# A change to a kernel

A Trainium2 kernel in Tile. Each change is traced through the code before it is run; then its result is given, and at the end why.

## The inputs

From the reference program:

~~~python
D_MODEL = 1024
BATCH = 1
SEQ = 2048
DEPTH = 1
CTX_LEN = 256
GRID_W = 64
EPS = 1e-6
NEG_INF = -1e30
GDN_HEADS = 4
GDN_DK = 128
GDN_DV = 128
GDN_QKV = GDN_HEADS * (2 * GDN_DK + GDN_DV)
GDN_WIDTH = GDN_HEADS * GDN_DV
SHORT_CONV = 5
CHUNK = 64
ATT_HEADS = 8
ATT_KV_HEADS = 2
ATT_GROUP = ATT_HEADS // ATT_KV_HEADS
ATT_HD = 64
ATT_WIDTH = ATT_HEADS * ATT_HD
ATT_KV_WIDTH = ATT_KV_HEADS * ATT_HD
WINDOW = 128
ATT_BLOCK = 128
ROPE_BASE = 10000.0
AXIS_DIM = ATT_HD // 2
STATE_SIZES = (GDN_QKV, 2 * GDN_HEADS, 2 * GDN_HEADS, ATT_KV_WIDTH, ATT_KV_WIDTH)
REST_SIZES = (GDN_WIDTH, ATT_WIDTH, ATT_WIDTH, D_MODEL, D_MODEL)
N_STATE = GDN_QKV + 4 * GDN_HEADS + 2 * ATT_KV_WIDTH
N_IN = N_STATE + GDN_WIDTH + 2 * ATT_WIDTH + 2 * D_MODEL
kernel_name = 'hybrid_gdn_swa_prefix_dit'
_drawn_inputs = setup_inputs
def setup_inputs(seed: int = 0) -> dict:
    key = jax.random.key(seed)
    ks = jax.random.split(key, 18)
    f32 = jnp.float32
    def nrm(k, shape, s):
        return jax.random.normal(k, shape, f32) * s
    x = nrm(ks[0], (BATCH, SEQ, D_MODEL), 1.0)
    c = nrm(ks[1], (BATCH, D_MODEL), 1.0)
    ctx = nrm(ks[2], (BATCH, CTX_LEN, D_MODEL), 1.0)
    c_ctx = nrm(ks[3], (D_MODEL,), 1.0)
    norm_w = 1.0 + nrm(ks[4], (DEPTH, D_MODEL), 0.02)
    w_mod = nrm(ks[5], (DEPTH, D_MODEL, 3 * D_MODEL), 0.5 * D_MODEL ** -0.5)
    b_mod = nrm(ks[6], (DEPTH, 3 * D_MODEL), 0.01)
    w_in = nrm(ks[7], (DEPTH, D_MODEL, N_IN), D_MODEL ** -0.5)
    conv_w = nrm(ks[8], (DEPTH, SHORT_CONV, GDN_QKV), SHORT_CONV ** -0.5)
    a_log = jnp.log(jax.random.uniform(ks[9], (DEPTH, 2, GDN_HEADS), f32, 1.0, 16.0))
    dt = jnp.exp(jax.random.uniform(ks[10], (DEPTH, 2, GDN_HEADS), f32, math.log(1e-3), math.log(1e-1)))
    dt_bias = dt + jnp.log(-jnp.expm1(-dt))
    gdn_norm_w = 1.0 + nrm(ks[11], (DEPTH, GDN_DV), 0.02)
    q_norm_w = 1.0 + nrm(ks[12], (DEPTH, ATT_HD), 0.02)
    k_norm_w = 1.0 + nrm(ks[13], (DEPTH, ATT_HD), 0.02)
    sink = nrm(ks[14], (DEPTH, ATT_HEADS), 0.5)
    w_proj_a = nrm(ks[15], (DEPTH, GDN_WIDTH, D_MODEL), GDN_WIDTH ** -0.5)
    w_proj_b = nrm(ks[16], (DEPTH, ATT_WIDTH, D_MODEL), ATT_WIDTH ** -0.5)
    w_out = nrm(ks[17], (DEPTH, D_MODEL, D_MODEL), D_MODEL ** -0.5)
    return {'x': x, 'c': c, 'ctx': ctx, 'c_ctx': c_ctx, 'norm_w': norm_w, 'w_mod': w_mod,
            'b_mod': b_mod, 'w_in': w_in, 'conv_w': conv_w, 'a_log': a_log, 'dt_bias': dt_bias,
            'gdn_norm_w': gdn_norm_w, 'q_norm_w': q_norm_w, 'k_norm_w': k_norm_w, 'sink': sink,
            'w_proj_a': w_proj_a, 'w_proj_b': w_proj_b, 'w_out': w_out}
def setup_inputs(seed=0):
    import zlib
    import numpy as np
    out = dict(_drawn_inputs(seed))
    spreads = {}
    factors = {'ctx': 7.737,
     'c_ctx': 3.769,
     'norm_w': 8.0,
     'b_mod': 8.0,
     'a_log': 3.843,
     'gdn_norm_w': 8.0,
     'q_norm_w': 8.0,
     'k_norm_w': 8.0,
     'sink': 8.0}
    for name, (base, spread) in spreads.items():
        noise = np.random.default_rng([zlib.crc32(name.encode()), seed]).standard_normal(out[name].shape)
        drawn = base * np.exp(spread * noise) if base else spread * noise
        out[name] = jnp.asarray(drawn.astype(out[name].dtype))
    for name, factor in factors.items():
        out[name] = (out[name] * factor).astype(out[name].dtype)
    return out
~~~

## The kernel

This version passes the check below. Parts that the changes do not touch are left out, as marked.

~~~python
from contextlib import ExitStack, nullcontext
import numpy as np
import concourse.bass as bass
import concourse.tile as tile
from concourse import mybir
F32 = mybir.dt.float32
F32R = mybir.dt.float32r
BF16 = mybir.dt.bfloat16
AF = mybir.ActivationFunctionType
ALU = mybir.AluOpType
AX = mybir.AxisListType
PSUM = bass.MemoryType.PSUM
DRAM = bass.MemoryType.DRAM
L, LC, D = 2048, 256, 1024
KT = D // 128
NB, NCB = L // 128, LC // 128
NC = NB + NCB
H = 4
EPS = 1e-6
C_ST, C_QB = 1536, 2320
C_ZA, C_ZB, C_GA, C_GB = 1808, 2832, 3344, 4368
NST = 272
VB, SB, KB = 1, 1, 1
def f32(ap):
    return ap.bitcast(F32)
def hybrid(tc, ins, out, dbg=None, upto=9):
    nc = tc.nc
    V, S, G, T = nc.vector, nc.scalar, nc.gpsimd, nc.tensor
    ctx = ExitStack()
    with ctx:
        _hybrid(ctx, tc, nc, V, S, G, T, ins, out, dbg, upto)
def _hybrid(ctx, tc, nc, V, S, G, T, ins, out, dbg, upto):
    dma = nc.sync.dma_start
    adma = nc.scalar.dma_start
    dram = ctx.enter_context(tc.tile_pool(name="dram", bufs=1, space=DRAM))
    cst = ctx.enter_context(tc.tile_pool(name="cst", bufs=1))
    pers = ctx.enter_context(tc.tile_pool(name="pers", bufs=1))
    def dscr(name, shape, dt=F32):
        return dram.tile(shape, dt, name=name)
    def mem(tag):
        if dbg is not None:
            print("MEM", tag, tile.free_sbuf_bytes_per_partition(tc))
    def dump(name, t):
        if dbg is not None and name in dbg:
            dma(dbg[name], t)
    ident = cst.tile([128, 128], F32, name="ident")
    dma(ident, ins["k_mats"][0])
    identr = cst.tile([128, 128], F32R, name="identr")
    V.tensor_copy(identr, ident)
    w_in = ins["w_in"][0]
    expo = cst.tile([128, 2], F32, name="expo")
    V.memset(expo[:, 0:1], -0.5)
    V.memset(expo[:, 1:2], 0.5)
    def rsq(o, x, j=0):
        G.tensor_tensor(o, x, expo[:, j:j + 1].to_broadcast(list(x.shape)), op=ALU.pow)
    modA = pers.tile([128, KT, 2], F32, name="modA")
    modB = pers.tile([128, KT, 2], F32, name="modB")
    silc = pers.tile([128, KT, 2], F32, name="silc")
    bg = pers.tile([128, NC, 16], F32, name="bg")
    al = pers.tile([128, 8], F32, name="al")
    dtb = pers.tile([128, 8], F32, name="dtb")
    rstd = pers.tile([128, NC], F32, name="rstd")
    beta = pers.tile([128, NC, 8], F32, name="beta")
    g = pers.tile([128, NC, 8], F32, name="g")
    ghi = pers.tile([128, NC, 8], F32R, name="ghi")
    glo = pers.tile([128, NC, 8], F32R, name="glo")
    many = lambda nm, n, shape: [dscr(f"{nm}{i}", shape) for i in range(n)]
    Ksp = dscr("Ksp", [2, 2, 128, NC * 128])
    Vsp = dscr("Vsp", [NC, 128, 2, 128])
# ... lines 70 to 92 left out
    def hpool(name, groups):
        p = tc.tile_pool(name=name, bufs=1, side="right", reuse_waits="tile")
        hpools.append(p)
        p_ = p.__enter__()
        for gi in groups:
            n = LC if gi == 4 else 512
            hh[gi] = p_.tile([128, KT, n], F32R, name=f"hh{gi}", tag=f"hh{gi}")
            hl[gi] = p_.tile([128, KT, n], F32R, name=f"hl{gi}", tag=f"hl{gi}")
        return p_
    hh, hl = {}, {}
    hA = hpool("hA", [0, 1])
    hpool("hB", [2])
    pst = {"left": None, "right": None, "n": 0}
    def psum_phase(side, **banks):
        if pst[side]:
            pst[side][0].__exit__(None, None, None)
            pst[side] = None
        if banks:
            pst["n"] += 1
            pool = tc.tile_pool(name=f"ps{pst['n']}", bufs=1, space=PSUM, side=side, reuse_waits="tile")
            pst[side] = (pool, pool.__enter__(), banks)
            for tag, n in banks.items():
                pst[side][1].tile([128, 1024 if tag == "sc" else 512], F32, name=f"{tag}_", tag=tag, bufs=n)
    def psum(tag, shape, dt=F32, name=None):
        _, p, banks = pst["left" if tag in pst["left"][2] else "right"]
        return p.tile(shape, dt, name=name or tag, tag=tag, bufs=banks[tag])
    def acc(shape, dt=F32, name="acc"):
        return psum("acc", shape, dt, name)
    psum_phase("left", acc=3)
    psum_phase("right", hps=4, kt=1)
    def hsrc(c):
        if c < NCB:
            return hh[4][:, :, c * 128:c * 128 + 128], hl[4][:, :, c * 128:c * 128 + 128]
        b = c - NCB
        o = (b % 4) * 128
        return hh[b // 4][:, :, o:o + 128], hl[b // 4][:, :, o:o + 128]
    def scalars1():
# ... lines 130 to 133 left out
        V.tensor_scalar(beta, beta, 1.0, None, op0=ALU.add)
        V.reciprocal(beta, beta)
        buf = py.tile([128, 516], F32, name="spb", tag="y", bufs=4)
# ... lines 137 to 139 left out
        S.activation(e, e, AF.Exp, scale=-1.0)
        V.tensor_scalar(d, e, 2.0, None, op0=ALU.add)
        V.reciprocal(d, d)
        V.tensor_tensor(e, e, d, op=ALU.mult)
        V.tensor_tensor(d, e, e, op=ALU.mult)
        p = py.tile([128, 512], F32, name="spp", tag="cacc")[:, 0:144].rearrange("p (c n) -> p c n", n=8)
# ... lines 146 to 149 left out
        V.tensor_tensor(p, p, e, op=ALU.mult)
        V.tensor_scalar(xx, xx, 0.0, None, op0=ALU.max)
        V.scalar_tensor_tensor(p, p, 2.0, xx, op0=ALU.mult, op1=ALU.add)
        V.tensor_tensor(g, p, al.unsqueeze(1).to_broadcast(sh), op=ALU.mult)
        V.tensor_copy(ghi, g)
        V.tensor_tensor(glo, g, f32(ghi), op=ALU.subtract)
    def decays(pool, matr, c, le, ge):
        dps = psum("gps", [128, H, 128], name="dps")
        n = 0
        for d, m in ((0, le), (1, ge)):
            for gx in (ghi, glo):
                gm = (pool.tile([128, H, 128], F32R, name="gm", bufs=2) if n < 2 else pb.tile([128, H, 128], F32R, name="gm", tag="dtl", bufs=1) if n == 2 else pb.tile([128, H, 128], F32R, name="gm", tag="st"))
# ... lines 162 to 169 left out
        dt = pb.tile([128, H, 128], F32, name="dt", tag="o")
        S.activation(dt, dps, AF.Exp)
        adma(Dsp[c], dt)
    def mod_gate(pool, ones):
        for n in range(2):
            cs_ = slice(2 * D + n * 512, 2 * D + n * 512 + 512)
            gacc = pool.tile([128, 512], F32, name="gacc", bufs=1)
            for k in range(KT):
                wm = pool.tile([128, 512], F32, name="wmg", bufs=2)
# ... lines 179 to 183 left out
            yield
            gsum = psum(f"gd{n}", [1, 512], name=f"gsum{n}")
            T.matmul(gsum, lhsT=ones[:, 0:1], rhs=gacc, start=True, stop=True)
            grow = ev.tile([1, 512], F32, name="grow", tag="rt")
# ... lines 188 to 192 left out
    def weights(src, kt, by_act=False):
        wh = wq.tile([128, KT, 128], F32R, name="wh")
        wl = wq.tile([128, KT, 128], F32R, name="wl")
        for k in range(0, kt, 4):
            wr = wq.tile([128, 4, 128], F32, name="wr", bufs=2)
            dma(wr, src[k * 128:(k + 4) * 128].rearrange("(k p) c -> p k c", p=128))
            if by_act:
                S.copy(wh[:, k:k + 4], wr)
            else:
                G.tensor_scalar(wh[:, k:k + 4], wr, 1.0, 1.0, op0=ALU.mult, op1=ALU.mult)
            V.tensor_tensor(wl[:, k:k + 4], wr, f32(wh[:, k:k + 4]), op=ALU.subtract)
        return wh, wl
    ORDER = [8, 9, 10, 11, 4, 5, 6, 7]
    if True:
        px_ = tc.tile_pool(name="p0x", bufs=4, reuse_waits="tile")
        px = px_.__enter__()
        pm_ = tc.tile_pool(name="p0m", bufs=1, side="right", reuse_waits="tile")
        pm = pm_.__enter__()
        rows = pm.tile([40, 128], F32, name="rows")
        for r, n, src in ((0, 8, ins["c"]), (8, 8, ins["c_ctx"].rearrange("(o n) -> o n", o=1)),
                          (16, 8, ins["norm_w"]), (24, 16, ins["b_mod"][:, 0:2 * D])):
            dma(rows[r:r + n], src.rearrange("o (k p) -> (o k) p", p=128))
        cols = psum("kt", [128, 40], name="cols")
        T.transpose(cols, rows, ident[0:40, 0:40])
        craw = pm.tile([128, 40], F32, name="craw")
        V.tensor_copy(craw, cols)
        cc_ = craw[:, 0:16].rearrange("p (c k) -> p k c", c=2)
        nw, bm = craw[:, 16:24], craw[:, 24:40]
        ct = pm.tile([128, KT, 2], F32, name="ct")
        S.activation(ct, cc_, AF.Tanh, scale=0.5)
        V.scalar_tensor_tensor(ct, ct, 1.0, cc_, op0=ALU.add, op1=ALU.mult)
        V.tensor_scalar(silc, ct, 0.5, None, op0=ALU.mult)
        sil4 = pm.tile([128, KT, 4], F32R, name="sil4")
        V.tensor_copy(sil4[:, :, 0:2], silc)
        V.tensor_tensor(sil4[:, :, 2:4], silc, f32(sil4[:, :, 0:2]), op=ALU.subtract)
        sel = pm.tile([4, 2], F32, name="sel")
        V.tensor_tensor(sel, ident[0:4, 0:2], ident[0:4, 2:4], op=ALU.add)
        def load_x(c):
            xt = px.tile([128, D], F32, name="xt")
            src = ins["ctx"][0, c * 128:(c + 1) * 128] if c < NCB else ins["x"][0, (c - NCB) * 128:(c - NCB + 1) * 128]
            dma(xt, src)
            return xt
        def norm_x(c, xt):
            ss = px.tile([128, 2], F32, name="ss")
            for j in range(2):
                junk = px.tile([128, 512], BF16, name="junk", bufs=1)
# ... lines 239 to 241 left out
                else:
                    junk2 = px.tile([128, 512], BF16, name="junk2", bufs=1)
# ... lines 244 to 250 left out
        modT = pm.tile([128, 16, 2], F32, name="modT")
        for j in range(2):
            mps = [psum("acc" if n == 0 else "hps", [4, 512], name=f"mps{n}") for n in range(2)]
            for k in range(KT):
                wm = pm.tile([128, D], F32, name="wm", bufs=7)
                wm_dma = dma(wm, ins["w_mod"][0, k * 128:(k + 1) * 128, j * D:j * D + D])
                wmh = pm.tile([128, D], F32R, name="wmh", bufs=2)
                wml = pm.tile([128, D], F32R, name="wml", bufs=2)
                S.copy(wmh, wm)
                V.tensor_tensor(wml, wm, f32(wmh), op=ALU.subtract)
                for w in (wmh, wml):
                    for n in range(2):
# ... lines 263 to 268 left out
            mrow = pm.tile([4, D], F32, name="mrow", tag="wm", bufs=7)
            for n in range(2):
                (V.tensor_copy if n % 2 else S.copy)(mrow[:, n * 512:n * 512 + 512], mps[n])
            mtp = psum("kt", [128, 8, 2], name="mtp")
            for i in range(8):
                T.matmul(mtp[:, i], lhsT=mrow[:, i * 128:i * 128 + 128], rhs=sel, start=True, stop=True)
# ... lines 275 to 280 left out
        def make_h(xts, hi, lo, cc):
            n = len(xts) * 128
            for k in range(0, KT, 2):
                h32 = px.tile([128, 2, 256], F32, name="h32", bufs=2)
                for i in range(2):
                    ps = psum("hps", [128, 512])
                    for j, xt in enumerate(xts):
                        T.transpose(ps[:, j * 128:(j + 1) * 128], xt[:, (k + i) * 128:(k + i + 1) * 128], ident)
                    S.activation(h32[:, i, :n], ps[:, :n], AF.Identity, scale=modA[:, k + i, cc:cc + 1],
                                 bias=modB[:, k + i, cc:cc + 1])
                G.tensor_scalar(hi[:, k:k + 2], h32[:, :, :n], 1.0, 1.0, op0=ALU.mult, op1=ALU.mult)
                V.tensor_tensor(lo[:, k:k + 2], h32[:, :, :n], f32(hi[:, k:k + 2]), op=ALU.subtract)
# ... lines 293 to 295 left out
        pa_ = tc.tile_pool(name="p1a", bufs=2, side="right", reuse_waits="tile")
        pa = pa_.__enter__()
        pw_ = tc.tile_pool(name="p1w", bufs=1, side="right", reuse_waits="tile")
        pw = pw_.__enter__()
        make_h(pre, hh[4], hl[4], 1)
        def tm_weights(col, n):
            wh = pw.tile([128, KT, NST], F32R, name="wh", tag="wh")
            wl = pw.tile([128, KT, NST], F32R, name="wl", tag="wl")
            for k in range(KT):
                wr = pw.tile([128, NST], F32, name="wr", tag="wr", bufs=3)
                dma(wr[:, :n], w_in[k * 128:(k + 1) * 128, col:col + n])
                S.copy(wh[:, k, :n], wr[:, :n])
                V.tensor_tensor(wl[:, k, :n], wr[:, :n], f32(wh[:, k, :n]), op=ALU.subtract)
            return wh[:, :, :n], wl[:, :, :n]
        def tm_dense(c, wh, wl, n):
            ps = acc([128, 512], name="tmps")
            xh, xl = hsrc(c)
            for k in range(KT):
                T.matmul(ps[:, :n], lhsT=xh[:, k], rhs=wh[:, k], start=k == 0, stop=False)
                T.matmul(ps[:, :n], lhsT=xl[:, k], rhs=wh[:, k], start=False, stop=False)
                T.matmul(ps[:, :n], lhsT=xh[:, k], rhs=wl[:, k], start=False, stop=k == KT - 1)
            return ps[:, :n]
# ... lines 318 to 322 left out
        def norm_w(pool, nm):
            wn = pool.tile([128, 2, 64], F32, name="wn", bufs=1)
            with tc.issue_after(wm_dma.ins):
                dma(wn[:, 0], ins[nm].to_broadcast([128, 64]))
            x, y = (wn[:, j].rearrange("p (a h f) -> p a h f", a=2, h=2) for j in range(2))
            G.tensor_copy(y[:, :, 0], x[:, :, 1])
            G.tensor_copy(y[:, :, 1], x[:, :, 0])
            return wn
        wn = norm_w(pa, "k_norm_w")
        def qk_norm_rope(pool, bufs, ps, nh, c, wn):
            ps = ps.rearrange("p (h d) -> p h d", d=64)
            sq = pool.tile([128, 4, 64], F32, name="sq", tag="sq", bufs=bufs)
            S.activation(sq[:, :nh], ps, AF.Square)
            ss = pool.tile([128, 4], F32, name="ssn", bufs=bufs)
# ... lines 337 to 339 left out
            xn = pool.tile([128, 4, 64], F32, name="xn", bufs=bufs)[:, :nh]
# ... lines 341 to 345 left out
            cw = pool.tile([128, 2, 64], F32, name="cw", bufs=bufs)
# ... lines 347 to 349 left out
            t2 = pool.tile([128, 4, 64], F32, name="t2", tag="sq", bufs=bufs)[:, :nh]
# ... lines 351 to 358 left out
        def state_pair(c, pss):
            vst = pa.tile([128, 2, 2, 2, 64], F32R, name="vst", bufs=VB)
            sq = pa.tile([128, 4, 64], F32, name="sq", bufs=SB)
# ... lines 362 to 368 left out
            ss = pa.tile([128, 4], F32, name="ssn")
# ... lines 370 to 372 left out
            xn = pa.tile([128, 4, 64], F32, name="xn", bufs=SB)
# ... lines 374 to 379 left out
            else:
                cw = pa.tile([128, 2, 2, 64], F32, name="cw")
# ... lines 382 to 384 left out
                t2 = pa.tile([128, 4, 64], F32, name="t2", tag="sq", bufs=SB)
# ... lines 386 to 394 left out
            kh = pa.tile([128, 4, 2, 2, 64], F32R, name="kh", bufs=KB)
# ... lines 396 to 398 left out
            ks = pa.tile([128, 2, 2, 2, 128], F32, name="ks", bufs=KB)
# ... lines 400 to 407 left out
        def q_block(pool, c, hv, ps, wn):
            y = qk_norm_rope(pool, 2, ps, 4, c, wn)
            qh = pb.tile([128, 4, 2, 64], F32R, name="qh", tag="st")
            S.copy(qh[:, :, 0], y)
            V.tensor_tensor(qh[:, :, 1], y, f32(qh[:, :, 0]), op=ALU.subtract)
            kt = psum("zt", [128, 4, 128], F32R)
            for h in range(4):
                T.transpose(kt[:, h], qh[:, h].rearrange("p x d -> p (x d)"), identr)
            qs = pb.tile([128, 4, 128], F32, name="qs", tag="o")
            S.copy(qs, f32(kt))
            adma(Qsp[c - NCB, :, hv * 4:hv * 4 + 4], qs)
        mem("p1a")
        state_pair(0, [tm_dense(c, wh, wl, NST) for c in range(NCB)])
        for gi in range(8):
# ... lines 422 to 429 left out
            if gi == 7:
                px_.__exit__(None, None, None)
                wq_ = tc.tile_pool(name="wts", bufs=2, reuse_waits="tile")
# ... lines 433 to 439 left out
    pers2_ = tc.tile_pool(name="pers2", bufs=1)
    pers2 = pers2_.__enter__()
    mats = pers2.tile([128, 5, 128], F32, name="mats")
    dma(mats, ins["k_mats"][1:6].rearrange("m p c -> p m c"))
    le, ge, gt, lt, ones = (mats[:, j] for j in range(5))
    br = pers2.tile([128, NC, 8], F32, name="br")
    brs = pers2.tile([128, NC, 8], F32, name="brs")
    npre = pers2.tile([128, NC, 8], F32, name="npre")
    suf = pers2.tile([128, NC, 8], F32, name="suf")
    tot = pers2.tile([128, NC, 8], F32, name="tot")
    ssk = pers2.tile([128, NC, H], F32, name="ssk")
    rk2 = pers2.tile([128, NC, H], F32, name="rk2")
    rin = pers2.tile([128, NC, H], F32, name="rin")
    alpha = pers2.tile([128, NB, H], F32, name="alpha")
    cw = pers2.tile([128, 12, 5], F32, name="cw")
    def fm_dense(ps, w, xh, xl, kt=KT):
        wh, wl = w
        for k in range(kt):
            T.matmul(ps, lhsT=wh[:, k], rhs=xh[:, k], start=k == 0, stop=False)
            T.matmul(ps, lhsT=wh[:, k], rhs=xl[:, k], start=False, stop=False)
            T.matmul(ps, lhsT=wl[:, k], rhs=xh[:, k], start=False, stop=k == kt - 1)
    def scalars2(pool):
# ... lines 462 to 470 left out
        V.tensor_tensor(brs, br, suf, op=ALU.mult)
        for j in range(2):
            ps = psum("zt", [72, 128])
            T.transpose(ps, br[:, j * 9:j * 9 + 9].rearrange("p c d -> p (c d)"), ident)
            bt = pool.tile([72, 128], F32, name="bt", tag="st")
# ... lines 476 to 478 left out
    ev_ = tc.tile_pool(name="ev", bufs=2, reuse_waits="tile")
    ev = ev_.__enter__()
    py_ = tc.tile_pool(name="p1y", bufs=2, reuse_waits="tile")
    py = py_.__enter__()
    pb_ = tc.tile_pool(name="p1b", bufs=2, reuse_waits="tile")
# ... lines 484 to 487 left out
    def conv(y, m, n):
        a = py.tile([128, 512], F32, name="cacc")[:, :n]
        S.activation(a, y[:, 0:n], AF.Copy, scale=cw[:, m, 0:1])
        for t in range(1, 5):
            V.scalar_tensor_tensor(a, y[:, t:t + n], cw[:, m, t:t + 1], a, op0=ALU.mult, op1=ALU.add)
        S.activation(y[:, 0:n], a, AF.Tanh, scale=0.5)
        last_conv[0] = V.scalar_tensor_tensor(a, y[:, 0:n], 1.0, a, op0=ALU.add, op1=ALU.mult)
        return a
    def decay_of(h, c0, nn):
        dt = pb.tile([128, 4, 128], F32, name="dtl", bufs=1)[:, :nn]
        dma(dt, Dsp[c0:c0 + nn, :, h].rearrange("c p i -> p c i"))
        return dt
    def spill_blocks(d, t, c0, nn, h):
        for b in range(2):
            r = slice(b * 64, b * 64 + 64)
            dma(Nsp[d][c0:c0 + nn, h, b].rearrange("c r i -> r c i"), t[r, :, r])
        dma(offsp[d][c0:c0 + nn, :, h].rearrange("c r i -> r c i"), t[64:128, :, 0:64])
    def finish(m, z, c0, n):
# ... lines 506 to 510 left out
        if m < 4:
            dma(qTsp[h, :, b0 * 128:b0 * 128 + n], z)
            kT = pb.tile([128, 4, 128], F32, name="kTl", tag="st")
# ... lines 514 to 519 left out
        if m < 8:
            dt = decay_of(h, c0, nn)
            for j in range(nn):
                junk = pb.tile([128, 128], BF16, name="junk", bufs=1)
# ... lines 524 to 528 left out
            p = pb.tile([128, 4, 128], F32, name="p", tag="o")[:, :nn]
# ... lines 530 to 534 left out
        if m >= 4:
            st = pb.tile([128, 4, 128], F32, name="st")[:, :nn]
            S.copy(st, ps[:, :nn])
            spill((ksp if m < 8 else vsp)[c0:c0 + nn, :, h], st)
        if 4 <= m < 8:
# ... lines 540 to 542 left out
            pt = pb.tile([128, 4, 128], F32, name="pt", tag="o")[:, :nn]
            S.copy(pt, pps[:, :nn])
            spill_blocks(0, pt, c0, nn, h)
    def qkv(order, after, w=None, beside=()):
        w = w or weights(w_in[:, order[0] * 128:order[0] * 128 + 128], KT)
        beside = iter(beside)
        for mi, m in enumerate(order):
# ... lines 550 to 552 left out
            for si, (xh, xl, c0, n) in enumerate(segs):
                ps = acc([128, 512], name="lps")[:, :n]
                fm_dense(ps, w, xh, xl)
                y = py.tile([128, 516], F32, name="y", bufs=4)
# ... lines 557 to 589 left out
    dc_ = tc.tile_pool(name="decay", bufs=1, side="right", reuse_waits="tile")
    dc = dc_.__enter__()
    def all_decays():
        matr = ev.tile([128, 4, 128], F32R, name="matr", tag="rt")[:, 0:2]
        V.tensor_copy(matr, mats[:, 2:4])
        scalars1()
        for c in range(NC):
            decays(dc, matr, c, le, ge)
            yield
# ... lines 599 to 603 left out
    def q_pass(pool):
        wn = norm_w(pool, "q_norm_w")
        for hv in range(2):
            wh = pool.tile([128, KT, 256], F32R, name="qwh", bufs=1)
            wl = pool.tile([128, KT, 256], F32R, name="qwl", bufs=1)
            col = C_QB + hv * 256
            for k in range(0, KT, 2):
                wr = wq.tile([128, 2, 256], F32, name="wrq", tag="wr")
# ... lines 612 to 618 left out
    with tc.tile_pool(name="q_pass", bufs=2, side="right", reuse_waits="tile") as pq:
        jobs = q_pass(pq)
        qkv([0, 1, 2, 3], None, None, jobs)
        for _ in jobs:
            pass
    bs_ = tc.tile_pool(name="base", bufs=1, side="right", reuse_waits="tile")
    bs = bs_.__enter__()
    def runs(chunks):
        out = []
        for i, c in enumerate(chunks):
            if out and c == out[-1][1] + out[-1][2]:
                out[-1][2] += 1
            else:
                out.append([i, c, 1])
        return out
    def base(si, npool, pool, fr, bk):
        n = 8 * len(fr)
        h1 = max(32, n)
        N = npool.tile([128, 64, 64], F32, name="N")
        nb = npool.tile([128, 64], F32, name="nb")
# ... lines 639 to 653 left out
        A = N[0:h1 + n]
        for m in range(1, 63):
            tmp = pool.tile([128, 1376], F32, name="btmp")
# ... lines 657 to 662 left out
        for q in range(4):
            r, w = slice(q * 16, q * 16 + 16), 64 - q * 16
            G.affine_select(A[:, r, q * 16:], A[:, r, q * 16:], pattern=[[1, 16], [-1, w]], base=0,
                            channel_multiplier=0, compare_op=ALU.is_gt, fill=0.0)
        V.memset(A.rearrange("p r c -> p (r c)")[:, ::65], 1.0)
        for d, chunks in ((0, fr), (1, bk)):
            p0 = d * h1
            dma(Xset[d][si].rearrange("c h b r j -> (c h b) (r j)"), N[p0:p0 + n].rearrange("p r j -> p (r j)"))
            for ci, c in enumerate(chunks):
                Xsp[d][c] = Xset[d][si][ci]
        yield 1
    def base4(fr, bk):
        N = bs2.tile([128, 64, 64], F32, name="N")
        nb = bs2.tile([128, 64], F32, name="nb")
        buf = bs2.tile([128, 1376], F32, name="btmp")
        X = buf[:, 0:1024].rearrange("p (r s) -> p r s", s=16)
# ... lines 679 to 699 left out
        for d, chunks in ((0, fr), (1, bk)):
            for ci, c in enumerate(chunks):
                for q in range(4):
                    p0 = q * 32 + d * 16 + ci * 8
                    dma(X4sp[d, ci, q], X[p0:p0 + 8])
    def rest(ev, m, by_act):
        col, dst, mm = ((C_ZA, zasp, m) if m < 4 else (C_ZB, zbsp, m - 4) if m < 8 else
                        (C_GA, gasp, m - 8) if m < 16 else (C_GB, gbsp, m - 16))
        w = weights(w_in[:, col + mm * 128:col + mm * 128 + 128], KT, by_act)
        return w, dst, mm
    def rest_run(ev, job, m, gi):
        w, dst, mm = job
        ps = acc([128, 512], name="rps")
        fm_dense(ps, w, hh[gi], hl[gi])
        t = ev.tile([128, 512], F32, name="rt", bufs=2)
        S.activation(t, ps, AF.Tanh, scale=0.5)
        if m < 8:
            V.scalar_tensor_tensor(t, t, 1.0, ps, op0=ALU.add, op1=ALU.mult)
        (dma if m < 8 else adma)(dst[gi][mm], t)
    BESIDE = 15
    PACE = -1
    NWO = 5
    LAT = lambda *cs: [NCB + c for c in cs]
    mem("p1b q")
    pb_.__exit__(None, None, None)
    py_.__exit__(None, None, None)
    psum_phase("right", mg0=1, mg1=1, og=1, gd0=1, gd1=1)
    def gates(ms, gis, beside=(), by_act=False):
        beside = iter(beside)
        job = rest(ev, ms[0], by_act)
        for i, m in enumerate(ms):
            for j, gi in enumerate(gis):
                rest_run(ev, job, m, gi)
                if j == 0:
                    nxt = rest(ev, ms[i + 1], by_act) if i + 1 < len(ms) else None
                    next(beside, None)
            job = nxt
    bs2_ = tc.tile_pool(name="base2", bufs=1, reuse_waits="tile")
    bs2 = bs2_.__enter__()
    with tc.tile_pool(name="gate", bufs=1, reuse_waits="tile") as gp:
        gates(list(range(24)), (2, 3), mod_gate(gp, ones), by_act=True)
    LAST = (LAT(14, 15), LAT(0, 1))
    for si, (fr, bk, np_) in enumerate((([0, 1] + LAT(*range(0, 6)), [0, 1] + LAT(*range(10, 16)), bs),
                                        (LAT(*range(6, 14)), LAT(*range(2, 10)), bs2))):
        with tc.issue_after(last_conv[0].ins):
            for _ in base(si, np_, bs2, fr, bk):
                pass
# ... lines 747 to 752 left out
    def paced(i):
        return tc.issue_after(units_done[i]) if 0 <= i < len(units_done) else nullcontext()
    def att_consts(pool):
        kc = pool.tile([128, 2, 2, LC], F32R, name="kc")
        for h in range(2):
            dma(f32(kc[:, h]), Ksp[h, :, :, 0:LC].rearrange("x p t -> p x t"))
        vc = pool.tile([128, NCB, 2, 128], F32R, name="vc")
        dma(f32(vc), Vsp[0:NCB].rearrange("c p h x -> p c h x"))
        band = pool.tile([128, 9, 128], F32, name="band", bufs=1)
        G.memset(band, 0.0)
# ... lines 763 to 765 left out
        sk = pool.tile([128, 2, 8], F32, name="sk")
        dma(sk[:, 0], ins["sink"].to_broadcast([128, 8]))
        V.tensor_scalar(sk[:, 1], sk[:, 0], -1.0, None, op0=ALU.mult)
        return kc, vc, sk, band
    def attention(pool, big, blocks, cc):
        kc, vc, sk, band = cc
        def queries(n):
            lo_b, hi_b = max(n - 1, 0), min(n + 1, NB - 1)
            nw_ = hi_b - lo_b + 1
            W = nw_ * 128
            t0 = (NCB + lo_b) * 128
            qT = pool.tile([128, 8, 128], F32R, name="qT")
            dma(f32(qT), Qsp[n])
            kw = big.tile([128, 2, 2, 384], F32R, name="kw")
            for h in range(2):
                dma(f32(kw[:, h, :, :W]), Ksp[h, :, :, t0:t0 + W].rearrange("x p t -> p x t"))
            vw = pool.tile([128, 3, 2, 128], F32R, name="vw", bufs=2)
            dma(f32(vw[:, :nw_]), Vsp[NCB + lo_b:NCB + hi_b + 1].rearrange("c p h x -> p c h x"))
            return kw, vw, qT, nw_
        def scores(n, kv, qq):
            kw, vw, qT, nw_ = qq
            W = nw_ * 128
            p = big.tile([128, 4, 640], F32, name="pr", bufs=3)
            sm = pool.tile([128, 4, 4], F32, name="sm", bufs=3)
            for h in range(4):
                ps = psum("sc", [128, 1024])
                o = 512 - W
                hd = kv * 4 + h
                q = qT[:, hd]
                T.matmul(ps[:, o:512], lhsT=q, rhs=kw[:, kv, 0, :W], start=True, stop=False)
                T.matmul(ps[:, o:512], lhsT=q, rhs=kw[:, kv, 1, :W], start=False, stop=True)
                T.matmul(ps[:, 512:768], lhsT=q, rhs=kc[:, kv, 0], start=True, stop=False)
                T.matmul(ps[:, 512:768], lhsT=q, rhs=kc[:, kv, 1], start=False, stop=True)
                s_ = p[:, h, :W + 256]
                b0 = 128 if n == 0 else 640 if n == NB - 1 else 0
                V.tensor_tensor_reduce(s_, ps[:, o:768], band[:, b0:b0 + W + 256], -0.125, sk[:, 1, hd:hd + 1],
                                       ALU.add, ALU.min, sm[:, h, 1:2])
                S.activation(s_, s_, AF.Exp, scale=-1.0, bias=sm[:, h, 1:2], accum_out=sm[:, h, 2:3])
            es = pool.tile([128, 4], F32, name="es")
            V.tensor_tensor(es, sm[:, :, 1], sk[:, 0, kv * 4:kv * 4 + 4], op=ALU.add)
            S.activation(es, es, AF.Exp)
            V.tensor_tensor(es, es, sm[:, :, 2], op=ALU.add)
# ... lines 808 to 812 left out
        def weighted(n, kv, qq, p):
            kw, vw, qT, nw_ = qq
            szb = pool.tile([64, 4, 128], F32, name="szb", bufs=1)
            gate = lambda t: t[n // 4][kv * 2:kv * 2 + 2, :, n % 4 * 128:n % 4 * 128 + 128].rearrange(
                "m (e d) t -> d (m e) t", e=2)
            dma(szb, gate(zbsp))
            av = psum("av", [128, 4, 128])
            nk = nw_ + NCB
            for kb in range(nk):
                pt = psum("pt", [128, 4, 128])
                for h in range(4):
                    T.transpose(pt[:, h], p[:, h, kb * 128:kb * 128 + 128], ident)
                ph = big.tile([128, 4, 128], F32R, name="ph")
                S.copy(ph, pt)
                pl = pool.tile([128, 4, 128], F32R, name="pl")
                V.tensor_tensor(pl, pt, f32(ph), op=ALU.subtract)
                v = vw[:, kb, kv] if kb < nw_ else vc[:, kb - nw_, kv]
                T.matmul(av, lhsT=v, rhs=ph, start=kb == 0, stop=False)
                last = T.matmul(av, lhsT=v, rhs=pl, start=False, stop=kb == nk - 1)
            units_done.append(last.ins)
            t = pool.tile([64, 4, 128], F32, name="avt", bufs=1)
            S.copy(t, av[64:128])
            V.tensor_tensor(t, av[0:64], t, op=ALU.add)
            G.tensor_tensor(t, t, szb, op=ALU.mult)
            dma(gate(ybsp), t)
        units = [(n, kv) for n in blocks for kv in range(2)]
        qs, pr = {}, {}
        def start(i):
            n, kv = units[i]
            if n not in qs:
                qs[n] = queries(n)
            pr[i] = scores(n, kv, qs[n])
        AHEAD = 2
        for i in range(AHEAD):
            start(i)
        for i, (n, kv) in enumerate(units):
            if i + AHEAD < len(units):
                start(i + AHEAD)
            weighted(n, kv, qs[n], pr.pop(i))
    def in_step(products):
        first = None
        for h in range(H):
            for p in products:
                with tc.issue_after(first.ins) if first else nullcontext():
                    i = p(h)
                first = i
    def merge(pool, cs):
        hs = range(H)
        Xs, offs, tp = [], [], []
        for d, c in enumerate(cs):
            X = pool.tile([128, H, 128], F32, name=f"mx{d}", bufs=2)
            G.memset(X, 0.0)
            if c in LAST[d]:
                x4 = pool.tile([128, 4, H, 16], F32, name="x4")
                for b in range(2):
                    bs_ = slice(b * 64, b * 64 + 64)
                    for q in range(4):
                        dma(x4[bs_, q], X4sp[d, LAST[d].index(c), q, b::2].rearrange("h r s -> r h s"))
# ... lines 871 to 875 left out
            off = pool.tile([128, H, 64], F32, name=f"moff{d}", bufs=2)
# ... lines 877 to 879 left out
        for d in range(2):
            tps = psum(f"mg{d}", [128, H, 128], name="mtp")
            for h in hs:
                if d == 0:
                    T.transpose(tps[:, h], Xs[0][:, h], ident)
                else:
                    T.transpose(tps[:, h, 64:128], Xs[1][64:128, h], ident[64:128, 64:128])
            tp.append(tps)
        brb = [br[:, c, d * 4:d * 4 + 4].unsqueeze(2).to_broadcast([128, H, 64]) for d, c in enumerate(cs)]
        y0, y1 = offs[0], pool.tile([128, H, 64], F32, name="my1")
        W, X = pool.tile([128, H, 128], F32, name="mw", bufs=2), Xs[1]
        S.copy(W, tp[0])
        V.tensor_tensor(y1[64:128], tp[1][64:128, :, 64:128], brb[1][64:128], op=ALU.mult)
        yps = [psum(f"mg{d}", [128, H, 128], name="myp") for d in range(2)]
        in_step([lambda h: T.matmul(yps[0][0:64, h, 0:64], lhsT=offs[0][64:128, h], rhs=W[64:128, h, 64:128],
                                    start=True, stop=True),
                 lambda h: T.matmul(yps[1][64:128, h, 0:64], lhsT=offs[1][64:128, h], rhs=y1[64:128, h],
                                    start=True, stop=True)])
        V.tensor_tensor(y0[0:64], yps[0][0:64, :, 0:64], brb[0][0:64], op=ALU.mult)
        S.copy(y1[0:64], yps[1][64:128, :, 0:64])
        eps_ = [psum(f"mg{d}", [128, H, 128], name="mep") for d in range(2)]
        in_step([lambda h: T.matmul(eps_[0][0:64, h, 0:64], lhsT=Xs[0][0:64, h, 0:64], rhs=y0[0:64, h],
                                    start=True, stop=True),
                 lambda h: T.matmul(eps_[1][64:128, h, 0:64], lhsT=y1[0:64, h], rhs=X[0:64, h, 0:64],
                                    start=True, stop=True)])
        S.activation(W[0:64, :, 64:128], eps_[0][0:64, :, 0:64], AF.Copy, scale=-1.0)
        S.activation(X[64:128, :, 0:64], eps_[1][64:128, :, 0:64], AF.Copy, scale=-1.0)
        return W, X
    def scan_consts(pool):
        gw = pool.tile([128, 1], F32, name="gw")
        dma(gw, ins["gdn_norm_w"][0].rearrange("(p o) -> p o", o=1))
        V.tensor_scalar(gw, gw, 0.5, None, op0=ALU.mult)
        al2 = pool.tile([128, NB, H], F32, name="al2")
        V.tensor_tensor(al2, alpha, alpha, op=ALU.mult)
        V.tensor_scalar(al2, al2, 1.0 / 128, None, op0=ALU.mult)
        return gw, al2
    def finalize(pool, b, o, cs, d):
        gw, al2 = cs
        ss = pool.tile([128, H], F32, name="fss", bufs=2)
        for h in range(H):
            junk = pool.tile([128, 128], BF16, name="fjunk")
# ... lines 921 to 925 left out
        V.tensor_tensor(o, o, ss.unsqueeze(2).to_broadcast([128, H, 128]), op=ALU.mult)
        sza = pool.tile([128, H, 128], F32, name="sza", bufs=2)
        dma(sza, zasp[b // 4][:, :, b % 4 * 128:b % 4 * 128 + 128].rearrange("h p t -> p h t"))
        def rest():
            ps = psum(f"mg{1 - d}", [128, H, 128], name="fps")
            for h in range(H):
                T.transpose(ps[:, h], o[:, h], ident)
            V.scalar_tensor_tensor(sza, ps, gw, sza, op0=ALU.mult, op1=ALU.mult)
            dma(yasp[b // 4][:, :, b % 4 * 128:b % 4 * 128 + 128].rearrange("h p t -> p h t"), sza)
        return rest
    def scan(pool, pool2, cs):
        state = [None, None]
        orders = ([0, 1] + LAT(*range(NB)), [1, 0] + LAT(*range(NB - 1, -1, -1)))
        seen = set()
        late = []
        def bc(t, d, c):
            return t[:, c, d * 4:d * 4 + 4].unsqueeze(2).to_broadcast([128, H, 128])
        def chain(d, st, W):
            c = orders[d][st]
            last = st == NC - 1
            k4 = pool.tile([128, H, 128], F32, name=f"k4{d}", bufs=2)
            if not last:
                dma(k4, ksp[c])
            x = pool.tile([128, H, 128], F32, name=f"x{d}", bufs=2)
# ... lines 950 to 952 left out
            if S0 is not None:
                kT4 = pool.tile([128, H, 128], F32, name=f"kT{d}")
                dma(kT4, kTsp[:, :, c * 128:(c + 1) * 128].rearrange("h p t -> p h t"))
                ps = psum(f"gd{d}", [128, H, 128], name="ksps")
                for h in range(H):
                    T.matmul(ps[:, h], lhsT=kT4[:, h], rhs=S0[:, h], start=True, stop=True)
                for h in range(H):
                    V.scalar_tensor_tensor(x[:, h], ps[:, h], npre[:, c, d * 4 + h:d * 4 + h + 1], x[:, h],
                                           op0=ALU.mult, op1=ALU.add)
            vps = psum(f"gd{d}", [128, H, 128], name="vps")
            for h in range(H):
                T.matmul(vps[:, h], lhsT=W[:, h], rhs=x[:, h], start=True, stop=True)
            if not last:
                v3 = pool.tile([128, H, 128], F32, name=f"v3{d}")
                V.tensor_tensor(v3, vps, bc(brs, d, c), op=ALU.mult)
            v2 = None
            if c >= NCB:
                v2 = pool.tile([128, H, 128], F32, name=f"v2{d}", bufs=2)
                for h in range(H):
                    S.activation(v2[:, h], vps[:, h], AF.Copy, scale=br[:, c, d * 4 + h:d * 4 + h + 1])
            if not last:
                sps = psum(f"gd{d}", [128, H, 128], name="sps")
                for h in range(H):
                    T.matmul(sps[:, h], lhsT=k4[:, h], rhs=v3[:, h], start=True, stop=True)
                S1 = pool.tile([128, H, 128], F32, name=f"S{d}", bufs=2)
# ... lines 978 to 985 left out
        def output(d, st, S0, v2):
            c = orders[d][st]
            b = c - NCB
            qT4 = pool2.tile([128, H, 128], F32, name=f"qT{d}", bufs=2)
            dma(qT4, qTsp[:, :, b * 128:(b + 1) * 128].rearrange("h p t -> p h t"))
            qd = pool2.tile([128, H, 128], F32, name=f"qd{d}", bufs=2)
            dma(qd, QDsp[b])
            sgn = 1 if d == 0 else -1
            G.affine_select(qd, qd, pattern=[[0, H], [sgn, 128]], base=0, channel_multiplier=-sgn,
                            compare_op=ALU.is_ge, fill=0.0)
            aps = psum("og", [128, H, 128], name="aps")
            for h in range(H):
                T.matmul(aps[:, h], lhsT=qT4[:, h], rhs=S0[:, h], start=True, stop=True)
            oa = pool2.tile([128, H, 128], F32, name=f"oa{d}", bufs=2)
            if b in seen:
                dma(oa, osp[b].rearrange("p (h d) -> p h d", d=128))
                for h in range(H):
                    V.scalar_tensor_tensor(oa[:, h], aps[:, h], npre[:, c, d * 4 + h:d * 4 + h + 1], oa[:, h],
                                           op0=ALU.mult, op1=ALU.subtract)
            else:
                V.tensor_tensor(oa, aps, bc(npre, d, c), op=ALU.mult)
            ops_ = psum("og", [128, H, 128], name="ops")
            for h in range(H):
                T.matmul(ops_[:, h], lhsT=qd[:, h], rhs=v2[:, h], start=True, stop=True)
            V.tensor_tensor(oa, ops_, oa, op=ALU.subtract)
            if b in seen:
                late.append((b, oa, d))
# ... lines 1013 to 1015 left out
        W = merge(pool, [orders[d][0] for d in range(2)])
        for st in range(NC):
# ... lines 1018 to 1020 left out
            if st + 1 < NC:
                W = merge(pool, [orders[d][st + 1] for d in range(2)])
# ... lines 1023 to 1029 left out
    with tc.tile_pool(name="scan", bufs=1, side="right", reuse_waits="tile") as scp:
        scl_ = tc.tile_pool(name="scan2", bufs=1, reuse_waits="tile")
        scl = scl_.__enter__()
        cs = scan_consts(scl)
        gates(list(range(4)), (1, 0))
        with tc.high_priority(tc.cur_priority):
            scan(scp, scl, cs)
        gates(list(range(4, BESIDE)), (1, 0))
# ... lines 1038 to 1040 left out
    def proj_w():
        wp.extend([hA.tile([128, 4, D], F32R, name=f"wp{x}", tag=f"h{x}{a}") for x in "hl"] for a in range(2))
        for j in range(2):
            cs_ = slice(j * 512, j * 512 + 512)
            for a, nm in enumerate(("w_proj_a", "w_proj_b")):
                wh, wl = wp[a]
                for k in range(4):
                    wr = wq.tile([128, 512], F32, name="wpr", tag="wr", bufs=2)
                    dma(wr, ins[nm][0, k * 128:k * 128 + 128, cs_])
                    S.copy(wh[:, k, cs_], wr)
                    G.tensor_tensor(wl[:, k, cs_], wr, f32(wh[:, k, cs_]), op=ALU.subtract)
            yield
    def load_y(pool, gi):
        yy = []
        for src, po, tags in ((yasp, wq, ("wh", "wl")), (ybsp, pool, ("ybh", "ybl"))):
            hs, ls = [], []
            for k in range(4):
                if k % 2 == 0:
                    yh = po.tile([128, 2, 512], F32R, name="yh", tag=tags[0])
                    yl = po.tile([128, 2, 512], F32R, name="yl", tag=tags[1])
                yr = wq.tile([128, 512], F32, name="yr", tag="wr", bufs=2)
                dma(yr, src[gi][k])
                S.copy(yh[:, k % 2], yr)
                V.tensor_tensor(yl[:, k % 2], yr, f32(yh[:, k % 2]), op=ALU.subtract)
                hs.append(yh[:, k % 2])
                ls.append(yl[:, k % 2])
            yy.append((hs, ls))
        return yy
    def project(pool, wp, gi, yy=None, first=-99):
        yy = yy or load_y(pool, gi)
        for m in range(KT):
            i = first + m
            us = []
            ms = slice(m * 128, m * 128 + 128)
            for j, tsp in enumerate((gasp, gbsp)):
                ps = acc([128, 512], name="pps")
                (wh, wl), (hs, ls) = wp[j], yy[j]
                with paced(i):
                    for k in range(4):
                        T.matmul(ps, lhsT=wh[:, k, ms], rhs=hs[k], start=k == 0, stop=False)
                        T.matmul(ps, lhsT=wh[:, k, ms], rhs=ls[k], start=False, stop=False)
                        T.matmul(ps, lhsT=wl[:, k, ms], rhs=hs[k], start=False, stop=k == 3)
                if j == 0:
                    t = ev.tile([128, 512], F32, name="ta", tag="rt", bufs=2)
                else:
                    t = pool.tile([128, 512], F32, name="tb")
                dma(t, tsp[gi][m])
                V.scalar_tensor_tensor(t, t, 1.0, ps, op0=ALU.add, op1=ALU.mult)
                us.append(t)
            (V if gi == 3 else G).tensor_tensor(us[0], us[0], us[1], op=ALU.add)
            dma(ysp[gi][:, m], us[0])
    psum_phase("left")
    psum_phase("right")
    psum_phase("left", acc=1)
    psum_phase("right", sc=2, pt=2, av=1)
    al_ = tc.tile_pool(name="attl", bufs=2, reuse_waits="tile")
    al = al_.__enter__()
    ar_ = tc.tile_pool(name="attr", bufs=2, side="right", reuse_waits="tile")
    ar = ar_.__enter__()
    attention(al, ar, [4 * gi + j for gi in (1, 2, 0, 3) for j in range(4)], att_consts(al))
    gates(list(range(BESIDE, 24)), (1, 0))
    wp = []
    halves = proj_w()
    with tc.tile_pool(name="proj", bufs=2, reuse_waits="tile") as pj:
        next(halves)
        yy = load_y(pj, 1)
        next(halves)
        for j, gi in enumerate((1, 2, 0)):
            project(pj, wp, gi, yy, 8 * j + 8 + PACE)
            yy = None
        mem("r2")
        psum_phase("right")
        psum_phase("left")
        psum_phase("left", acc=8)
        p_last = tc.cur_priority
        project(pj, wp, 3)
    ar_.__exit__(None, None, None)
    al_.__exit__(None, None, None)
    with tc.tile_pool(name="p4r", bufs=2, side="right", reuse_waits="tile") as pr4, \
            tc.tile_pool(name="p4", bufs=2, reuse_waits="tile") as p4:
        halves = [2 * gi + j for gi in (1, 2, 0, 3) for j in range(2)]
        def load_half(i):
            pool = pr4 if i % 2 == 0 else p4
            yh = pool.tile([128, KT, 256], F32R, name=f"yh{i % 2}", bufs=1)
            yl = pool.tile([128, KT, 256], F32R, name=f"yl{i % 2}", bufs=1)
            for k in range(0, KT, 2):
                yr = pr4.tile([128, 2, 256], F32, name="yq")
                adma(yr, ysp[halves[i] // 2][:, k:k + 2, halves[i] % 2 * 256:halves[i] % 2 * 256 + 256])
                S.copy(yh[:, k:k + 2], yr)
                V.tensor_tensor(yl[:, k:k + 2], yr, f32(yh[:, k:k + 2]), op=ALU.subtract)
            return yh, yl
        woh, wol = [], []
        with tc.high_priority(tc.cur_priority - p_last):
            yy = load_half(0)
            for k in range(KT):
                if k < NWO:
                    pool = pr4 if k < 2 else p4
                    woh.append(pool.tile([128, D], F32R, name=f"woh{k}", bufs=1))
                    wol.append(pool.tile([128, D], F32R, name=f"wol{k}", bufs=1))
                else:
                    if (k - NWO) % 2 == 0:
                        wo4 = hA.tile([128, 4, D], F32R, name="wo4", tag=("hh0", "hl0")[(k - NWO) // 2])
                    woh.append(wo4[:, (k - NWO) % 2 * 2])
                    wol.append(wo4[:, (k - NWO) % 2 * 2 + 1])
                for n in range(2):
                    ns = slice(n * 512, n * 512 + 512)
                    wr = pr4.tile([128, 512], F32, name="wor", bufs=4)
                    adma(wr, ins["w_out"][0, k * 128:(k + 1) * 128, ns])
                    S.copy(woh[k][:, ns], wr)
                    G.tensor_tensor(wol[k][:, ns], wr, f32(woh[k][:, ns]), op=ALU.subtract)
        gbc = p4.tile([128, D], F32, name="gbc", bufs=1)
        dma(gbc, gsp.to_broadcast([128, D]))
        for i, hb in enumerate(halves):
            yh, yl = load_half(i) if i else yy
            tiles = [(tb, n, acc([128, 512], name="ops")) for tb in range(2) for n in range(2)]
            def products(tb, n, ps, ks):
                sl = slice(tb * 128, tb * 128 + 128)
                ns = slice(n * 512, n * 512 + 512)
                for k in ks:
                    T.matmul(ps, lhsT=yh[:, k, sl], rhs=woh[k][:, ns], start=k == 0, stop=False)
                    T.matmul(ps, lhsT=yh[:, k, sl], rhs=wol[k][:, ns], start=False, stop=False)
                    T.matmul(ps, lhsT=yl[:, k, sl], rhs=woh[k][:, ns], start=False, stop=k == KT - 1)
            if i == 0:
                for t in tiles:
                    products(*t, range(NWO))
            for tb, n, ps in tiles:
                products(tb, n, ps, range(NWO if i == 0 else 0, KT))
                b = hb * 2 + tb
                ns = slice(n * 512, n * 512 + 512)
                if n == 0:
                    xr = p4.tile([128, D], F32, name="xr")
                    dma(xr, ins["x"][0, b * 128:(b + 1) * 128])
                t = p4.tile([128, 512], F32, name="og")
# ... lines 1174 to 1183 left out
    wq_.__exit__(None, None, None)
    psum_phase("left")
def constants():
    i = np.arange(128)
# ... lines 1188 to 1192 left out
    cols = np.tile(np.arange(64, dtype=np.float32), L // 64)
# ... lines 1194 to 1200 left out
_INS = ["x", "c", "ctx", "c_ctx", "norm_w", "w_mod", "b_mod", "w_in", "conv_w", "a_log", "dt_bias",
        "gdn_norm_w", "q_norm_w", "k_norm_w", "sink", "w_proj_a", "w_proj_b", "w_out"]
def kernel(**inputs):
    import concourse.bacc as bacc
    from concourse.bass_utils import run_bass_kernel_spmd
    nc = bacc.Bacc("TRN2", target_bir_lowering=False, num_devices=1)
    arrays, aps = {}, {}
    host = {n: np.ascontiguousarray(inputs[n]) for n in _INS}
    host.update(constants())
    for n, a in host.items():
        arrays[f"in_{n}_dram"] = a
        aps[n] = nc.dram_tensor(f"in_{n}_dram", a.shape, mybir.dt.from_np(a.dtype), kind="ExternalInput").ap()
    o = nc.dram_tensor("out_0_dram", (1, L, D), F32, kind="ExternalOutput").ap()
    with tile.TileContext(nc, schedule_with_timeline_sim=True) as tc:
        hybrid(tc, aps, o)
    r = run_bass_kernel_spmd(nc, [arrays], core_ids=[0])
    return r.results[0]["out_0_dram"]
~~~

## The check

Each version is built for the chip and then run in the instruction-level simulator with its race detector on. The run must end, and the outputs must be finite and agree with the reference within bounds. A version can fail by a data race, a semaphore race, a deadlock, NaN or inf, wrong values, a read of memory that it has not written, or a refusal by the build. The simulator fills memory that was never written with NaN and refuses most reads of bytes that still belong to an earlier tile. Tile gives a tile its slot at its first write; tiles of one tag take their slots in the order in which the code first writes them, while other ready work may be reordered; a deadlock over slots is found when the kernel is built.

## Change 1, to the kernel above

~~~diff
--- before.py
+++ after.py
@@ -112,7 +112,7 @@
             pool = tc.tile_pool(name=f"ps{pst['n']}", bufs=1, space=PSUM, side=side, reuse_waits="tile")
             pst[side] = (pool, pool.__enter__(), banks)
             for tag, n in banks.items():
-                pst[side][1].tile([128, 1024 if tag == "sc" else 512], F32, name=f"{tag}_", tag=tag, bufs=n)
+                pst[side][1].tile([128, 1024 if tag in ("sc", "pt") else 512], F32, name=f"{tag}_", tag=tag, bufs=n)
     def psum(tag, shape, dt=F32, name=None):
         _, p, banks = pst["left" if tag in pst["left"][2] else "right"]
         return p.tile(shape, dt, name=name or tag, tag=tag, bufs=banks[tag])
@@ -818,17 +818,32 @@
             dma(szb, gate(zbsp))
             av = psum("av", [128, 4, 128])
             nk = nw_ + NCB
-            for kb in range(nk):
-                pt = psum("pt", [128, 4, 128])
-                for h in range(4):
-                    T.transpose(pt[:, h], p[:, h, kb * 128:kb * 128 + 128], ident)
-                ph = big.tile([128, 4, 128], F32R, name="ph")
-                S.copy(ph, pt)
-                pl = pool.tile([128, 4, 128], F32R, name="pl")
-                V.tensor_tensor(pl, pt, f32(ph), op=ALU.subtract)
-                v = vw[:, kb, kv] if kb < nw_ else vc[:, kb - nw_, kv]
-                T.matmul(av, lhsT=v, rhs=ph, start=kb == 0, stop=False)
-                last = T.matmul(av, lhsT=v, rhs=pl, start=False, stop=kb == nk - 1)
+            for kb0 in range(0, nk, 2):
+                kbs = range(kb0, min(kb0 + 2, nk))
+                if len(kbs) == 2:
+                    pts = psum("pt", [128, 2, 2, 4, 64])
+                    last = None
+                    for j, kb in enumerate(kbs):
+                        for h in range(4):
+                            for half in range(2):
+                                r = slice(half * 64, half * 64 + 64)
+                                with tc.issue_after(last.ins) if last else nullcontext():
+                                    last = T.transpose(pts[:, half, j, h], p[r, h, kb * 128:kb * 128 + 128], ident[r, r])
+                    pt = [pts[:, :, j].rearrange("p x h q -> p h x q") for j in range(2)]
+                else:
+                    pts = psum("pt", [128, 4, 128])
+                    for h in range(4):
+                        T.transpose(pts[:, h], p[:, h, kb0 * 128:kb0 * 128 + 128], ident)
+                    pt = [pts.rearrange("p h (x q) -> p h x q", x=2)]
+                halves = lambda t: t.rearrange("p h (x q) -> p h x q", x=2)
+                for kb, src in zip(kbs, pt):
+                    ph = big.tile([128, 4, 128], F32R, name="ph")
+                    S.copy(halves(ph), src)
+                    pl = pool.tile([128, 4, 128], F32R, name="pl")
+                    V.tensor_tensor(halves(pl), src, halves(f32(ph)), op=ALU.subtract)
+                    v = vw[:, kb, kv] if kb < nw_ else vc[:, kb - nw_, kv]
+                    T.matmul(av, lhsT=v, rhs=ph, start=kb == 0, stop=False)
+                    last = T.matmul(av, lhsT=v, rhs=pl, start=False, stop=kb == nk - 1)
             units_done.append(last.ins)
             t = pool.tile([64, 4, 128], F32, name="avt", bufs=1)
             S.copy(t, av[64:128])
@@ -1092,7 +1107,7 @@
     psum_phase("left")
     psum_phase("right")
     psum_phase("left", acc=1)
-    psum_phase("right", sc=2, pt=2, av=1)
+    psum_phase("right", sc=2, pt=1, av=1)
     al_ = tc.tile_pool(name="attl", bufs=2, reuse_waits="tile")
     al = al_.__enter__()
     ar_ = tc.tile_pool(name="attr", bufs=2, side="right", reuse_waits="tile")
~~~

### Trace

1. The diff, hunk by hunk.
 - `psum_phase`: the placeholder tile of tag "pt" grows from 512 to 1024 fp32, from 2 KiB to 4 KiB per partition (two banks).
 - `weighted`: the loop over `kb` goes in pairs. A pair uses one `pts` of `[128, 2, 2, 4, 64]` and 16 half-height transposes chained by `tc.issue_after`. An odd last block uses the old four transposes. Evacuation goes through views with split columns; the `av` products are kept.
 - The attention phase has `pt=1` in place of `pt=2`.

2. PSUM space. The left side has `acc=1`, one bank. The right side has `sc=2` at 4 KiB each (four banks), `pt=1` at 4 KiB (two) and `av=1` (one). The sum is 1 + 4 + 2 + 1 = 8 banks, or 16384 bytes, exactly what the partition holds. Before, it was 1 + 4 + 2 + 1 as well. Tag "pt" is also given the `[128, 4, 128]` shape in the odd branch; a tag's slot takes the largest tile, so 2 KiB in a 4 KiB slot fits.

3. Layout of `pts`. The free strides in fp32 are half 512, j 256, h 64, q 1. Thus `pts[:, 0, ...]` is elements 0 to 511, the first bank, and `pts[:, 1, ...]` is 512 to 1023, the second. Each output `pts[:, half, j, h]` is 64 columns inside one bank: half 0, j 1, h 3 covers 448 to 511; half 1, j 0, h 0 covers 512 to 575. No output straddles a bank.

4. Shapes of one transpose. The input `p[r, h, kb * 128:kb * 128 + 128]` is 64 partitions by 128 columns, `ident[r, r]` is 64 by 64, and the output is 128 by 64. For half 1, `r` is 64 to 127, so input and identity both start at partition 64, and the diagonal block of the identity is again an identity. `merge` holds an operand set of the same form: `T.transpose(tps[:, h, 64:128], Xs[1][64:128, h], ident[64:128, 64:128])`. The result is key on the partition and query `half * 64 + q` on the column.

5. Can two row tiles write into one bank at once? The two halves occupy rows 0 to 63 and 64 to 127 of the array, hence different row groups that may run together. The Trainium skill's PSUM page says that two TensorE writes from different row tiles of one tiling mode into one bank and quadrant raise a collision, and that it is up to software to synchronize them. Run the loop: j 0, h 0, half 0 writes bank A from rows 0-63; half 1 writes bank B from rows 64-127; h 1, half 0 writes A again from rows 0-63. Through j 1, h 3, every write to A comes from the low row tile and every write to B from the high one. The leading `half` dimension of the tile shape closes this.

6. What of neighbours on TensorE? The `av` products, the score products and the `acc` products contract over 128 partitions and write other banks. A full-height transpose of the odd branch writes bank A, as the low row tile does. For `nk` = 5 the calls are pair, pair, single. The single is a new tile in the only slot, so its first write waits for the release of the pair's tile, whose `S.copy` and `V.tensor_tensor` readers themselves wait for all 16 transposes. Going from single to the next unit's pair has the same wait. Those writes are separated by semaphores, not just queue order.

7. Does a start flag of one transpose spoil another's data in the bank? A `first_mm` clears bits and leaves the data in place; nothing accumulates in `pts`, and each column range is written once. `av` lies in its own bank, with `start=kb == 0`, so its accumulation survives.

8. Evacuation views. `pts[:, :, j]` is `[128, 2, 4, 64]`, permuted to `[128, 4, 2, 64]` with strides 64, 512, 1. `halves(ph)` is `[128, 4, 2, 64]` with strides 128, 64, 1. Element (h, x, q) goes to column `h * 128 + x * 64 + q`, which is head h, query `x * 64 + q`: the layout the old `ph` had. The odd branch splits `p h (x q)` the same way. For j 1, `v` is taken at `kb` through `zip(kbs, pt)`, so values and keys match.

9. Are those operands legal? Three free dimensions fit the three-dimension patterns that the Vector `tensor_tensor` takes and the four that a tensor operand has. A read across two banks is stated as allowed on trn2, and `ps[:, o:768]` in `scores` spans two. `V.tensor_tensor(halves(pl), src, halves(f32(ph)))` has one PSUM input and one SBUF input, both starting at partition 0. Outputs are in SBUF, 4 bytes wide.

10. Now two engines on one bank. `S.copy` for j 1 reads both banks, and the `V.tensor_tensor` for j 0 reads them too; nothing in the data orders these. Could they collide? Tile's bank tracking serializes any same-bank pair of different engines within a tensor, reads included, and these are two views of one `pts`. The same tracking orders the j 0 copy after the j 1 transposes, which share its banks. This costs overlap and creates no race.

11. Slots and cycles. `pts` has one slot; a pair's readers need `ph` and `pl`, each with two slots. Middle trip, kb 2 and 3: `ph` for kb 2 waits for both products of kb 0, and those need only `ph`, `pl`, `vw` and `av` of kb 0, already evacuated. The single at kb 4 waits for the kb 3 readers, which wait for products of kb 1. Nothing earlier waits for something later. The `issue_after` chain restarts with `last = None` per pair and runs forward in program order on TensorE, so it adds no backward edge.

12. Names. `last` after the loop is always the final product: `nk` is 4 at n 0 and 15, ending on a pair, and 5 elsewhere, ending on a single; `stop=kb == nk - 1` falls on it. `units_done` thus keeps its meaning for `paced`. `halves` is local to `weighted`. `last.ins` on a transpose's result has the form already used on `T.matmul`; no printed line takes the value of a transpose, a small residual doubt.

13. Unwritten bytes. In a pair, 16 outputs of 64 columns fill all 1024, and both reads cover just those. In the odd branch only the 512 written are read. `p` is read up to column `nk * 128`, which equals `W + 256`, the width `scores` fills. Part of `scores` is left out, but its printed lines write `s_` to that width.

14. Weighing. No fault was found. The riskiest access is the pair of row tiles writing `pts` concurrently, closed by `pts[:, half, j, h]`, which gives each row tile a bank of its own; the second is the two-engine read of both banks, closed by bank tracking. The forecast is that the version will build and agree with the reference.

Verdict before the run: it passes the check (chance of passing: 83 in 100).

### Result

The version passed the check.

## Why change 1 passed

A near version failed with a data race:

~~~text
PsumBankConflict: PSUM bank conflict (core 0): PE WRITE(pt_14330) and the earlier PE WRITE(pt_14330) both use PSUM bank 6, partitions 0-31, and nothing orders them: the earlier instruction is PE instruction #6584 and engine PE is only synchronized with PE instructions through #6566. PSUM collision: two Tensor Engine matmuls from different row tiles (stationary operands at SBUF partitions 64 and 0, tiling mode 64x128) write the same PSUM bank quadrant (partitions 0-127 and 0-127) without ordering. The PE array runs different row tiles of one tiling mode concurrently; on trn2 this is NRT error 1004 (PSUM_COLLISION) at 4 or more fp32 columns per matmul and silently wrong sums at 1-2 columns.
[cut]
~~~

From that version to this one:

~~~diff
--- before.py
+++ after.py
@@ -113,5 +113,5 @@
             pst[side] = (pool, pool.__enter__(), banks)
             for tag, n in banks.items():
-                pst[side][1].tile([128, 1024 if tag == "sc" else 512], F32, name=f"{tag}_", tag=tag, bufs=n)
+                pst[side][1].tile([128, 1024 if tag in ("sc", "pt") else 512], F32, name=f"{tag}_", tag=tag, bufs=n)
     def psum(tag, shape, dt=F32, name=None):
         _, p, banks = pst["left" if tag in pst["left"][2] else "right"]
@@ -821,22 +821,25 @@
             for kb0 in range(0, nk, 2):
                 kbs = range(kb0, min(kb0 + 2, nk))
-                pts = [psum("pt", [128, 4, 128]) for _ in kbs]
                 if len(kbs) == 2:
+                    pts = psum("pt", [128, 2, 2, 4, 64])
                     last = None
-                    for x in range(2):
+                    for j, kb in enumerate(kbs):
                         for h in range(4):
                             for half in range(2):
-                                j = x ^ half
-                                r, kb = slice(half * 64, half * 64 + 64), kbs[j]
+                                r = slice(half * 64, half * 64 + 64)
                                 with tc.issue_after(last.ins) if last else nullcontext():
-                                    last = T.transpose(pts[j][:, h, r], p[r, h, kb * 128:kb * 128 + 128], ident[r, r])
+                                    last = T.transpose(pts[:, half, j, h], p[r, h, kb * 128:kb * 128 + 128], ident[r, r])
+                    pt = [pts[:, :, j].rearrange("p x h q -> p h x q") for j in range(2)]
                 else:
+                    pts = psum("pt", [128, 4, 128])
                     for h in range(4):
-                        T.transpose(pts[0][:, h], p[:, h, kb0 * 128:kb0 * 128 + 128], ident)
-                for kb, pt in zip(kbs, pts):
+                        T.transpose(pts[:, h], p[:, h, kb0 * 128:kb0 * 128 + 128], ident)
+                    pt = [pts.rearrange("p h (x q) -> p h x q", x=2)]
+                halves = lambda t: t.rearrange("p h (x q) -> p h x q", x=2)
+                for kb, src in zip(kbs, pt):
                     ph = big.tile([128, 4, 128], F32R, name="ph")
-                    S.copy(ph, pt)
+                    S.copy(halves(ph), src)
                     pl = pool.tile([128, 4, 128], F32R, name="pl")
-                    V.tensor_tensor(pl, pt, f32(ph), op=ALU.subtract)
+                    V.tensor_tensor(halves(pl), src, halves(f32(ph)), op=ALU.subtract)
                     v = vw[:, kb, kv] if kb < nw_ else vc[:, kb - nw_, kv]
                     T.matmul(av, lhsT=v, rhs=ph, start=kb == 0, stop=False)
@@ -1105,5 +1108,5 @@
     psum_phase("right")
     psum_phase("left", acc=1)
-    psum_phase("right", sc=2, pt=2, av=1)
+    psum_phase("right", sc=2, pt=1, av=1)
     al_ = tc.tile_pool(name="attl", bufs=2, reuse_waits="tile")
     al = al_.__enter__()
~~~

The weak point is the 64-row transposes. Each takes its operands from `p[r, h, ...]` and `ident[r, r]`, so half 0 runs in array rows 0-63 and half 1 in rows 64-127. The Trainium skill's PSUM page states the rule: two TensorE writes from different row tiles of one tiling mode may not be in one bank and quadrant together, and it is up to software to synchronize them. `tc.issue_after` gives queue order only.

The line that keeps it right is `pts = psum("pt", [128, 2, 2, 4, 64])`, written through `pts[:, half, j, h]`. `half` has a stride of 512 fp32, one bank, so within a pair all eight half-0 transposes write one bank and all eight half-1 transposes the other. Bank sharing with the preceding or following tile is separated by the single slot: the next tile waits for the `S.copy` and `V.tensor_tensor` that read the last.

The near version wrote `pts[j][:, h, r]` with `j = x ^ half`. Within one x consecutive transposes alternated banks, but at x 1 half 0 wrote the tile that half 1 had written at x 0, and the reverse. The message names this: stationary operands at partitions 64 and 0, mode 64x128, both in bank 6, nothing ordering them. Which loop trip gave the pair is not printed; the switch from x 0 to x 1 is likely.

On a chip. No chip run of this version is shown, and a pass in the simulator leaves that open.

The trace in hindsight. The forecast was right. Step 5 decided it: it ran the loop and found that writes to bank A come only from the low row tile and writes to B only from the high one. Step 6 closed the change of tile by the slot wait.

One sentence in step 11 is inexact: "`ph` for kb 2 waits for both products of kb 0". Only the first product and the `V.tensor_tensor` read `ph`; the second product reads `pl`, so it is `pl` for kb 2 that waits for it. The finding of no cycle stands.

The result settles the doubt of step 12, `last.ins` on a transpose. Step 13 rested on the printed lines of `scores` and said that part of it is left out.

To carry over. When a TensorE operation is split into row tiles, list for each PSUM bank and quadrant the start partitions of the operands that write it; two row tiles of one tiling mode in one bank and quadrant need a wait or an explicit drain between them, since issue order is not enough.
